# A change to a kernel

A Trainium2 kernel in raw Bass for eight cores. Each change is traced through the code before it is run; then its result is given, and at the end why.

## The inputs

From the reference program:

~~~python
D_MODEL = 1024
BATCH = 2
SEQ = 8192
DEPTH = 1
ATTN_HEADS = 8
HEAD_DIM = 64
ATTN_W = ATTN_HEADS * HEAD_DIM
MOBA_BLOCK = 256
MOBA_TOPK = 3
Q_CHUNK = 64
POOL_GROUPS = 4
POOL_GROUP_W = 128
POOL_W = POOL_GROUPS * POOL_GROUP_W
POOL_WINDOWS = (2, 4, 8, 16)
NUM_BUCKETS = 32
MAX_DISTANCE = 128
D_FF = 2816
CONV_W = 3
EPS = 1e-6
IN_W = 3 * ATTN_W + POOL_W + 2 * D_MODEL
def setup_inputs(seed: int = 0) -> dict:
    key = jax.random.key(seed)
    ks = jax.random.split(key, 20)
    L, D = DEPTH, D_MODEL
    nrm = lambda k, shape, s: jax.random.normal(k, shape, jnp.float32) * s
    return {
        "x": nrm(ks[0], (BATCH, SEQ, D), 1.0),
        "c": nrm(ks[1], (BATCH, D), 1.0),
        "ada_w": nrm(ks[2], (L, D, 6 * D), 0.1 * D ** -0.5),
        "ada_b": nrm(ks[3], (L, 6 * D), 0.02),
        "norm1_g": 1.0 + nrm(ks[4], (L, D), 0.05),
        "w_in": nrm(ks[5], (L, D, IN_W), D ** -0.5),
        "q_norm_g": 1.0 + nrm(ks[6], (L, HEAD_DIM), 0.05),
        "k_norm_g": 1.0 + nrm(ks[7], (L, HEAD_DIM), 0.05),
        "rel_bias": nrm(ks[8], (NUM_BUCKETS, ATTN_HEADS), 0.5),
        "pool_w": nrm(ks[9], (L, POOL_GROUPS, POOL_GROUP_W, POOL_GROUP_W), POOL_GROUP_W ** -0.5),
        "pool_scale": 1.0 + nrm(ks[10], (L, POOL_W), 0.1),
        "w_branch_attn": nrm(ks[11], (L, ATTN_W, D), ATTN_W ** -0.5),
        "w_branch_pool": nrm(ks[12], (L, POOL_W, D), POOL_W ** -0.5),
        "w_out": nrm(ks[13], (L, D, D), D ** -0.5),
        "norm2_g": 1.0 + nrm(ks[14], (L, D), 0.05),
        "w_up": nrm(ks[15], (L, D, 2 * D_FF), D ** -0.5),
        "conv_w": nrm(ks[16], (L, CONV_W, 2 * D_FF), CONV_W ** -0.5),
        "conv_b": nrm(ks[17], (L, 2 * D_FF), 0.02),
        "w_down": nrm(ks[18], (L, D_FF, D), D_FF ** -0.5),
    }
~~~

## The kernel

This version passes the check below. Parts that the changes do not touch are left out, as marked.

~~~python
import numpy as np
import ml_dtypes
from contextlib import ExitStack
import concourse.bass as bass
import concourse.mybir as mybir
from concourse.bass_utils import run_bass_kernel_spmd
F32 = mybir.dt.float32
BF16 = mybir.dt.bfloat16
AF = mybir.ActivationFunctionType
ALU = mybir.AluOpType
AX = mybir.AxisListType
ENGS = ['sync', 'scalar', 'vector', 'gpsimd', 'tensor']
NEG = -30000.0
EPS = 1e-6
NOWN = 16
NHT = 16
SCHED_PHASES = [True, True, True, True, True, True]
QT = NOWN * 128 + NHT
QP = QT + 112
class Op:
    __slots__ = ('eng', 'fn', 'deps', 'flag', 'val', 'sem', 'is_dma', 'dur', 'fin', 'mode', 'force', 'slack', 'bg')
class Prog:
    def __init__(self, nc, stack):
# ... lines 24 to 27 left out
        for e in ['scalar', 'vector', 'gpsimd', 'tensor']:
            self.esem[e] = stack.enter_context(nc.semaphore('es_' + e))
# ... lines 30 to 35 left out
        self.cur_slack = 0.0
        self.extra = None
    def _conf(self, key):
        name, slot = key if isinstance(key, tuple) else (key, None)
        st = self.state.setdefault(name, {})
        if slot is None:
            return name, slot, list(st.keys())
        ks = []
        if slot in st:
            ks.append(slot)
        if None in st:
            ks.append(None)
        return name, slot, ks
    def op(self, eng, fn, reads=(), writes=(), dma=None, dur=0.3, mode=None):
        o = Op()
        o.dur = dur
        o.fin = None
        o.mode = mode
        o.force = None
        o.slack = self.cur_slack
        o.bg = False
        o.eng = eng
        o.fn = fn
        o.deps = []
        o.flag = False
        o.val = None
        o.sem = None
        o.is_dma = dma is not None
        deps = o.deps
        if self.extra is not None:
            deps.append(self.extra)
        for key in reads:
            name, slot, ks = self._conf(key)
            st = self.state[name]
            for k in ks:
                w = st[k][0]
                if w is not None:
                    deps.append(w)
        for key in writes:
            name, slot, ks = self._conf(key)
            st = self.state[name]
            for k in ks:
                w, rd = st[k]
                if w is not None:
                    deps.append(w)
                deps.extend(rd)
        for key in reads:
            name, slot = key if isinstance(key, tuple) else (key, None)
            st = self.state[name]
            if slot not in st:
                st[slot] = [None, []]
            st[slot][1].append(o)
        for key in writes:
            name, slot = key if isinstance(key, tuple) else (key, None)
            st = self.state[name]
            if slot is None:
                st.clear()
            st[slot] = [o, []]
        if dma is not None:
            if dma not in self.dsem:
                self.dsem[dma] = [self.stack.enter_context(self.nc.semaphore('ds_' + dma)), 0, None]
            d = self.dsem[dma]
            if d[2] is not None:
                deps.append(d[2])
            d[1] += 16
            d[2] = o
            o.sem = d[0]
            o.val = d[1]
        self.ops.append(o)
        self.last = o
        return o
    def schedule(self, W=48, LAT=0.35):
        pend = {e: [] for e in ENGS}
# ... lines 109 to 116 left out
        while remaining:
            best = None
            for e in ENGS:
# ... lines 120 to 125 left out
                for o in w:
                    ready = te
                    ok = True
                    sl = o.slack
                    for d in o.deps:
                        f = d.fin
                        if f is None:
                            ok = False
                            break
                        f += (LAT if (d.eng != e or d.is_dma) else 0.15) + sl
                        if f > ready:
                            ready = f
                    if ok and e == 'tensor' and o.mode != pemode[0]:
                        ready = max(ready, te + 0.4)
                    if ok and o.bg:
                        ready = max(ready, te) + 0.25
                    if ok and (best is None or ready < best[0] - 1e-9):
# ... lines 143 to 158 left out
        self.sim_time = max(tnow.values())
    def emit(self, final=False):
        nc = self.nc
        if SCHED_PHASES[self.phase_idx]:
# ... lines 163 to 232 left out
def build_nc():
    nc = bass.Bass("TRN2", target_bir_lowering=False)
    din = lambda n, s, d=F32: nc.dram_tensor(n, list(s), d, kind="ExternalInput").ap()
# ... lines 236 to 244 left out
    traw_d = din("traw", [128, 8, 640])
# ... lines 246 to 258 left out
    wba_d = din("wba", [512, 1024])
# ... lines 260 to 263 left out
    convb_d = din("convb", [128, 44])
    wdown_d = din("wdown", [2816, 1024])
    shiftm_d = din("shiftm", [128, 64])
    out_d = nc.dram_tensor("out", [2048, 1024], F32, kind="ExternalOutput").ap()
    KS = nc.dram_tensor("KS", [8, 64, 8192], BF16, kind="Internal").ap()
    VS = nc.dram_tensor("VS", [8, 128, 64 * 64], BF16, kind="Internal").ap()
    QS = nc.dram_tensor("QS", [8, 64, QT], BF16, kind="Internal").ap()
    SGS = nc.dram_tensor("SGS", [16, 128, QT], BF16, kind="Internal").ap()
    X1S = nc.dram_tensor("X1S", [NOWN, 128, 1024], F32, kind="Internal").ap()
    ARENA_KB = 206
    with ExitStack() as st:
        arena = st.enter_context(nc.sbuf_tensor("arena", [128, ARENA_KB * 256], F32))
        psum = st.enter_context(nc.psum_tensor("psum", [128, 4096], F32))
        a32 = arena
        a16 = arena.bitcast(BF16)
        ps16 = psum.bitcast(BF16)
        P = Prog(nc, st)
        class Alloc:
            def __init__(self, base_kb, limit_kb):
                self.off = int(base_kb * 1024)
                self.limit = int(limit_kb * 1024)
            def __call__(self, shape, dt, parts=128):
                n = 1
                for s in shape:
# ... lines 288 to 299 left out
                return v
        def bank(i, n=512, parts=128, off=0):
            return psum[0:parts, i * 512 + off: i * 512 + off + n]
        def bank16(i, n=1024, parts=128):
            return ps16[0:parts, i * 1024: i * 1024 + n]
        def fs(ap):
            n = 1
            for d in ap.shape[1:]:
                n *= d
            return n
        def rk(n):
            return 32 if n <= 32 else (64 if n <= 64 else 128)
        def edur(eng, n):
            if eng == 'scalar':
                return 0.15 + n / 1150.0
            if eng == 'vector':
                return 0.16 + n / 950.0
            return 0.25 + n / 450.0
        def MM(out, lhsT, rhs, start, stop, R, W):
            d = max(0.07, 0.01 + fs(rhs) / 2350.0)
            if lhsT.dtype == F32:
                d *= 4
            P.op('tensor', lambda e: e.matmul(out, lhsT=lhsT, rhs=rhs, start=start, stop=stop), R, W, dur=d,
                 mode=(rk(lhsT.shape[0]), rk(fs(lhsT)), lhsT.dtype == F32, False))
        def TR(out, in_, ident, R, W):
            P.op('tensor', lambda e: e.transpose(out, in_, ident), R, W, dur=(0.42 if in_.dtype == F32 else 0.12),
                 mode=(rk(in_.shape[0]), rk(fs(in_)), in_.dtype == F32, True))
        def ACT(out, in_, func, R, W, **kw):
            P.op('scalar', lambda e: e.activation(out=out, in_=in_, func=func, **kw), R, W,
                 dur=edur('scalar', fs(in_)) + (0.1 if 'accum_out' in kw else 0.0))
        def DMA(q, out, in_, R, W, sem):
            nb = fs(out) * out.shape[0] * (4 if out.dtype == F32 else 2)
            P.op(q, lambda e: e.dma_start(out=out, in_=in_), R, W, dma=sem, dur=2.0 + nb / 120000.0)
        def TT(eng, out, in0, in1, op, R, W):
            P.op(eng, lambda e: e.tensor_tensor(out=out, in0=in0, in1=in1, op=op), R, W, dur=edur(eng, fs(out)))
        def TS(eng, out, in0, s1, s2, op0, op1, R, W):
            if op1 is None:
                P.op(eng, lambda e: e.tensor_scalar(out=out, in0=in0, scalar1=s1, scalar2=None, op0=op0), R, W,
                     dur=edur(eng, fs(out)))
            else:
                P.op(eng, lambda e: e.tensor_scalar(out=out, in0=in0, scalar1=s1, scalar2=s2, op0=op0, op1=op1), R, W,
                     dur=edur(eng, fs(out)))
        def STT(out, in0, scalar, in1, op0, op1, R, W):
            P.op('vector', lambda e: e.scalar_tensor_tensor(out=out, in0=in0, scalar=scalar, in1=in1, op0=op0, op1=op1), R, W,
                 dur=edur('vector', fs(out)))
        def CP(eng, out, in_, R, W):
            if eng == 'scalar':
                P.op('scalar', lambda e: e.copy(out, in_), R, W, dur=edur(eng, fs(out)))
            else:
                P.op(eng, lambda e: e.tensor_copy(out, in_), R, W, dur=edur(eng, fs(out)))
        def MEMSET(eng, ap, val, W):
            P.op(eng, lambda e: e.memset(ap, val), (), W, dur=edur(eng, fs(ap)))
        def RECIP(out, in_, R, W):
            P.op('vector', lambda e: e.reciprocal(out, in_), R, W, dur=0.08 + 8 * fs(out) / 900.0)
        crr = [0]
        def CDMA(out, in_, W, cast=False):
            crr[0] += 1
            q = 'gpsimd' if cast else 'sync'
            DMA(q, out, in_, (), W, ('cg%d' if cast else 'cs%d') % (crr[0] % 4))
        G = Alloc(0, 34)
# ... lines 360 to 362 left out
        ident_bf = G([128], BF16)
# ... lines 364 to 373 left out
        PA = Alloc(34, 52)
        p_own = PA([NOWN, 512], BF16)
        p_halo = PA([2, 512], BF16)
        attnT = Alloc(52, 85)([8, QT], BF16, parts=64)
        h2T = Alloc(173.5, 206)([8, QT], BF16)
        kmeanT = G([8, 32], BF16)
        T0 = Alloc(52, 200)
        cT = T0([8], F32)
        cact = T0([8], F32)
# ... lines 383 to 459 left out
        def zbank():
            zrr[0] += 1
            return 1 + (zrr[0] % 3)
        def own(wt):
            return wt < 64 and wt % 8 >= 6
        def hT_of(wt):
            if not own(wt):
                return hTs[wt % 2], ('hTs', wt % 2)
            gp, tl = (wt // 8) % 2, wt % 8 - 6
            return hTg[gp][:, :, tl * 128:(tl + 1) * 128], ('hTg%d' % gp, tl)
# ... lines 470 to 489 left out
        def headnorm(zb, dst, dkey, smk, sm):
            ACT(sq, bank(zb), AF.Square, [('ps', zb)], ['sq'])
            P.op('vector', lambda e: e.tensor_reduce(out=sm, in_=sq.rearrange("p (h d) -> p h d", d=64),
                                                      axis=AX.X, op=ALU.add), ['sq'], [smk])
            ACT(sm, sm, AF.Sqrt, [smk], [smk], scale=1.0 / 64.0, bias=epsb)
            RECIP(sm, sm, [smk], [smk])
            TT('vector', dst.rearrange("p (h d) -> p h d", d=64), bank(zb).rearrange("p (h d) -> p h d", d=64),
               sm.unsqueeze(2).to_broadcast([128, 8, 64]), ALU.mult, [('ps', zb), smk], [dkey])
# ... lines 498 to 599 left out
        ACT(kmp, kms, AF.Copy, ['kms', 'gk256'], ['kmp'], scale=gk256)
        kmT4 = kmeanT[0:64].rearrange("p (hp two) b -> p hp two b", two=2)
        DMA('sync', kmT4[:, :, 0, :], kmp[0:64], ['kmp'], [('kmeanT', 0)], 'kmt')
        DMA('sync', kmT4[:, :, 1, :], kmp[64:128], ['kmp'], [('kmeanT', 1)], 'kmt')
        P.emit()
        T2 = Alloc(85, 206)
        Kaug = [T2([8192], BF16, parts=96) for _ in range(2)]
        Vaug = [T2([64, 128], BF16) for _ in range(2)]
        Vld = T2([64 * 64], BF16)
        Qaug = [T2([QP], BF16, parts=96) for _ in range(2)]
        Ttab = T2([8, 640], F32)
        cmask = T2([640], F32)
        rb31 = T2([8], F32)
        validb = T2([17, 32], F32)
        notown = T2([17, 32], BF16)
        shiftm = T2([64], F32)
        gm = T2([17], F32)
        sc_off = T2.off
        PT = [T2([4, 256], BF16) for _ in range(3)]
        tmpS = T2([4, 256], F32)
        sc_end = T2.off
        GA_ = Alloc(sc_off / 1024.0, sc_end / 1024.0)
        gA = GA_([17, 32], F32)
        gB = GA_([17, 32], F32)
        gE = GA_([17, 32], F32)
        Mf = GA_([17, 96], BF16)
        SCK = [('PT', 0), ('PT', 1), ('PT', 2), 'tmpS']
        Osb = [T2([256], F32) for _ in range(2)]
        CDMA(Ttab, traw_d, ['Ttab'])
        CDMA(cmask, cmask_d, ['cmask'])
        CDMA(rb31, rb31_d, ['rb31'])
        CDMA(validb, validb_d, ['validb'])
        CDMA(notown, notown_d, ['notown'])
        CDMA(shiftm, shiftm_d, ['shiftm'])
        for i in range(2):
            CDMA(Kaug[i][64:96], onehot_d, [('Kaug1h', i)])
            MEMSET('gpsimd', Vaug[i][:, :, 64:128], 1.0, [('Vaug1', i)])
            MEMSET('gpsimd', Qaug[i][0:64, QT:QP], 0.0, [('Qaugz', i)])
        hbias = T2([8, 2, 2], F32)
        for h in range(8):
            STT(Ttab[:, h, :], Ttab[:, h, :], rb31[:, h:h + 1], cmask, ALU.subtract, ALU.add,
                ['Ttab', 'rb31', 'cmask'], ['Ttab'])
        for ktl in range(2):
            CP('vector', hbias[:, :, ktl, :], Ttab[:, :, 382 - 128 * ktl: 384 - 128 * ktl], ['Ttab'], ['hbias'])
        srr = [0]
        prr = [0]
        orr = [0]
        mrr = [0]
        def p2_loads(h):
            hbuf = h % 2
            DMA('sync', Kaug[hbuf][0:64], KS[h], ['KS'], [('Kaug', hbuf)], 'ka%d' % hbuf)
            DMA('sync', Vld, VS[h], ['VS'], ['Vld'], 'vld')
            vl3 = Vld.rearrange("p (t d) -> p t d", d=64)
            for qd in range(4):
                CP('vector', Vaug[hbuf][:, qd * 16:(qd + 1) * 16, 0:64], vl3[:, qd * 16:(qd + 1) * 16, :],
                   ['Vld'], [('Vaug', hbuf)])
            DMA('sync', Qaug[hbuf][0:64, 0:QT], QS[h], ['QS'], [('Qaug', hbuf)], 'qa%d' % hbuf)
        def p2_gate_all(h):
            hbuf = h % 2
            nt = 17
            gps = psum[:, 0:nt * 32].rearrange("p (t n) -> p t n", n=32)
            gk = [('ps', 0), ('ps', 1)]
            for ti in range(nt):
                MM(gps[:, ti, :], Qaug[hbuf][0:64, ti * 128:(ti + 1) * 128], kmeanT[0:64, h, :], True, True,
                   [('Qaug', hbuf), ('Qaugz', hbuf), 'kmeanT'], [('ps', ti // 16)])
            m = gm
            mb = m.unsqueeze(2).to_broadcast([128, nt, 32])
            def rmax(src):
                P.op('vector', lambda e: e.tensor_reduce(out=m, in_=src, axis=AX.X, op=ALU.max), SCK, ['gm'],
                     dur=0.15 + nt * 32 / 900.0)
            MEMSET('vector', Mf, 0.0, SCK)
            TT('vector', gA, gps, validb, ALU.add, gk + ['validb'], SCK)
            rmax(gA)
            TT('vector', gE, gA, mb, ALU.is_equal, ['gm'], SCK)
            STT(gB, gE, -2e30, gA, ALU.mult, ALU.add, [], SCK)
            rmax(gB)
            TT('vector', gE, gB, mb, ALU.is_equal, ['gm'], SCK)
            STT(gB, gE, -2e30, gB, ALU.mult, ALU.add, [], SCK)
            rmax(gB)
            TS('vector', m, m, -1e29, None, ALU.max, None, ['gm'], ['gm'])
            TT('vector', gE, gA, mb, ALU.is_ge, ['gm'], SCK)
            TS('vector', gE, gE, 1.0, -NEG, ALU.subtract, ALU.mult, [], SCK)
            TT('vector', Mf[:, :, 64:96], gE, notown, ALU.mult, ['notown'], SCK)
            for ti in range(nt):
                bk = 2 + ti // 8
                TR(ps16[0:96, bk * 1024 + (ti % 8) * 128: bk * 1024 + (ti % 8 + 1) * 128], Mf[:, ti, :], ident_bf,
                   SCK + ['ident_bf'], [('ps', bk)])
            for bk in range(2, 5):
                t_lo, t_hi = (bk - 2) * 8, min(nt, (bk - 1) * 8)
                if t_lo >= nt:
                    continue
                n_ = (t_hi - t_lo) * 128
                CP('vector', Qaug[hbuf][64:96, t_lo * 128: t_hi * 128], ps16[64:96, bk * 1024: bk * 1024 + n_],
                   [('ps', bk)], [('Qmask', hbuf)])
        pending_fin = []
        def p2_halo(h, oi):
            hbuf = h % 2
            Ops = bank(6, 16)
            Kk = [('Kaug', hbuf), ('Kaug1h', hbuf)]
            sp = srr[0] % 3
            srr[0] += 1
            sf = psum[:, sp * 1024: sp * 1024 + 992]
            for kt_ in range(62):
                MM(sf[:, kt_ * 16:(kt_ + 1) * 16], Kaug[hbuf][0:96, kt_ * 128:(kt_ + 1) * 128],
                   Qaug[hbuf][0:96, 2048:2064], True, True,
                   Kk + [('Qaug', hbuf), ('Qmask', hbuf)], [('ps', 2 * sp + kt_ // 32)])
            sk = [('ps', 2 * sp), ('ps', 2 * sp + 1)]
            for sl in range(8):
                v = sf.rearrange("p (k q) -> p k q", q=16)[:, 8 * sl + 4:8 * sl + 6, 2 * sl:2 * sl + 2]
                TT('vector', v, v, hbias[:, h, :, :], ALU.add, sk + ['hbias'], sk)
            pi = prr[0] % 3
            prr[0] += 1
            pf = PT[pi].rearrange("p k q -> p (k q)")
            ACT(pf[:, 0:992], sf, AF.Exp, sk, [('PT', pi)])
            for kt_ in range(62):
                MM(Ops, Vaug[hbuf][:, kt_, :], pf[:, kt_ * 16:(kt_ + 1) * 16], kt_ == 0, kt_ == 61,
                   [('Vaug', hbuf), ('Vaug1', hbuf), ('PT', pi)], [('ps', 6)])
        def p2_chunk(h, ci, hooks):
            hbuf = h % 2
            oi = orr[0] % 2
            orr[0] += 1
            ob = 6
            if ci == 8:
                nq, qc0 = 16, 2048
            else:
                b, nq, q0, qc0 = 4 * ci + 3, 256, 0, ci * 256
            Ops = bank(ob, nq)
            Kk = [('Kaug', hbuf), ('Kaug1h', hbuf)]
            if ci == 8:
                p2_halo(h, oi)
                for gi in sorted(hooks):
                    for fnc in hooks[gi]:
                        fnc(P.last)
            far = list(range(0, b - 1)) if ci < 8 else []
            fgroups = [far[i:i + 2] for i in range(0, len(far), 2)]
            groups = [(fgroups[0], False), ([b - 1, b], True)] + [(g, False) for g in fgroups[1:]] if ci < 8 else []
            npv = sum(2 * len(g) for g, _ in groups)
            pvc = 0
            for gi, (grp, near) in enumerate(groups):
                sp = srr[0] % 3
                srr[0] += 1
                sv = psum[:, sp * 1024:(sp + 1) * 1024].rearrange("p (k q) -> p k q", q=256)
                skeys = [('ps', 2 * sp + i) for i in range(len(grp))]
                for i, n in enumerate(grp):
                    for ktl in range(2):
                        kt_ = 2 * n + ktl
                        MM(sv[:, 2 * i + ktl, 0:nq], Kaug[hbuf][0:96, kt_ * 128:(kt_ + 1) * 128],
                           Qaug[hbuf][0:96, qc0:qc0 + nq], True, True,
                           Kk + [('Qaug', hbuf), ('Qmask', hbuf)], [('ps', 2 * sp + i)])
                pi = prr[0] % 3
                prr[0] += 1
                nk = 2 * len(grp)
                if near:
                    for i, n in enumerate(grp):
                        for ktl in range(2):
                            j0 = q0 + (128 if n == b else 384) - 128 * ktl
                            TT('vector', tmpS[:, 2 * i + ktl, 0:nq], sv[:, 2 * i + ktl, 0:nq],
                               Ttab[:, h, j0:j0 + nq], ALU.add, [('ps', 2 * sp + i), 'Ttab'], ['tmpS'])
                    ACT(PT[pi][:, 0:nk, 0:nq], tmpS[:, 0:nk, 0:nq], AF.Exp, ['tmpS'], [('PT', pi)])
                else:
                    ACT(PT[pi][:, 0:nk, 0:nq], sv[:, 0:nk, 0:nq], AF.Exp, skeys, [('PT', pi)])
                for i, n in enumerate(grp):
                    for ktl in range(2):
                        kt_ = 2 * n + ktl
                        MM(Ops, Vaug[hbuf][:, kt_, :], PT[pi][:, 2 * i + ktl, 0:nq], pvc == 0,
                           pvc == npv - 1, [('Vaug', hbuf), ('Vaug1', hbuf), ('PT', pi)], [('ps', ob)])
                        pvc += 1
                if gi in hooks:
                    for fnc in hooks[gi]:
                        fnc(P.last)
            CP('vector', Osb[oi][:, 0:nq], Ops, [('ps', ob)], [('Osb', oi)])
            def fin1(anchor):
                RECIP(Osb[oi][64:128, 0:nq], Osb[oi][64:128, 0:nq], [('Osb', oi)], [('Osb', oi)])
            def fin2(anchor):
                shp = psum[0:64, 7 * 512: 7 * 512 + nq]
                P.extra = anchor
                P.cur_slack = 1.0
                MM(shp, shiftm, Osb[oi][:, 0:nq], True, True, [('Osb', oi), 'shiftm'], [('ps', 7)])
                P.extra = None
                TT('vector', attnT[0:64, h, qc0:qc0 + nq], Osb[oi][0:64, 0:nq], shp, ALU.mult,
                   [('Osb', oi), ('ps', 7)], [('attnT', h)])
                P.cur_slack = 0.0
            pending_fin.append((fin1, fin2))
        p2_loads(0)
        p2_gate_all(0)
        p2_loads(1)
        for h in range(8):
            for ci in range(9):
                hooks = {}
                if pending_fin:
                    f1, f2 = pending_fin.pop(0)
                    hooks.setdefault(1, []).append(f1)
                    hooks.setdefault(min(5, 2 * ci + 1), []).append(f2)
                p2_chunk(h, ci, hooks)
            if h + 1 < 8:
                p2_gate_all(h + 1)
            if h + 2 < 8:
                p2_loads(h + 2)
        while pending_fin:
            f1, f2 = pending_fin.pop(0)
            f1(None)
            f2(None)
        P.emit()
        T3 = Alloc(85, 173.5)
        Wba = T3([8, 1024], BF16, parts=64)
        Wbp = T3([4, 1024], BF16)
        poolw = T3([4, 128], BF16)
        Wout = T3([8, 1024], BF16)
        Am = T3([16, 128], BF16)
        AH = T3([20, 128], BF16)
        AHH = T3([4, 8], BF16)
# ... lines 811 to 817 left out
        xo = T3([1024], F32)
        x1t = T3([1024], F32)
        tmp3 = T3([1024], F32)
        h2b = T3([1024], BF16)
        junk3 = T3([1024], BF16)
        small3 = T3([16], F32)
        CDMA(Wba, wba_d.rearrange("(h d) c -> d h c", d=64), ['Wba'], cast=True)
        CDMA(Wbp, wbp_d.rearrange("(g p) c -> p g c", p=128), ['Wbp'], cast=True)
        CDMA(poolw, poolw_d, ['poolw'], cast=True)
        CDMA(Wout, wout_d.rearrange("(k p) c -> p k c", p=128), ['Wout'], cast=True)
        CDMA(Am, amat_d, ['Am'])
        CDMA(AH, ah_d, ['AH'])
# ... lines 830 to 832 left out
        def warm(n):
            anchor = P.last
            for _ in range(n):
                P.extra = anchor
                MM(bank(1), Wout[:, 0, 0:128], Wout[:, 1, 0:512], True, True, ['Wout'], [('ps', 1)])
                P.last.bg = True
            P.extra = None
        xorr = [0]
        for (tf, ntl) in chunks:
            halo = tf == 16
            N = 16 if halo else ntl * 128
# ... lines 844 to 868 left out
            for mt in range(8):
                si = mt % 2
                DMA('sync', sgc[si][:, 0, 0:N], SGS[mt, :, tok0:tok0 + N], (), [('sgc', si)], 'sgc%d' % si)
                DMA('sync', sgc[si][:, 1, 0:N], SGS[8 + mt, :, tok0:tok0 + N], (), [('sgc', si)], 'sgc%d' % si)
                ba, bp = 2 + (mt % 2), 4 + (mt % 2)
                for hh in range(8):
                    MM(bank(ba, N), Wba[0:64, hh, mt * 128:(mt + 1) * 128], attnT[0:64, hh, tok0:tok0 + N],
                       hh == 0, hh == 7, ['Wba', 'attnT'], [('ps', ba)])
                for g in range(4):
                    MM(bank(bp, N), Wbp[:, g, mt * 128:(mt + 1) * 128], pool2T[:, g, 0:N], g == 0, g == 3,
                       ['Wbp', 'pool2T'], [('ps', bp)])
                TT('vector', t1[:, 0:N], bank(ba, N), sgc[si][:, 0, 0:N], ALU.mult, [('ps', ba), ('sgc', si)], ['t1'])
                TT('vector', t2[:, 0:N], bank(bp, N), sgc[si][:, 1, 0:N], ALU.mult, [('ps', bp), ('sgc', si)], ['t2'])
                TT('vector', mergedT[:, mt, 0:N], t1[:, 0:N], t2[:, 0:N], ALU.add, ['t1', 't2'], [('mergedT', mt)])
                warm(3)
# ... lines 884 to 964 left out
        for ti in range(NOWN):
# ... lines 966 to 976 left out
        P.emit(final=True)
    return nc
def _t5_bucket_np(d):
    n = np.maximum(d, 0)
    nf = np.maximum(n, 1).astype(np.float32)
    large = 16 + (np.log(nf / np.float32(16)) / np.float32(np.log(128 / 16)) * np.float32(16)).astype(np.int32)
    large = np.minimum(large, 31)
    return np.where(n < 16, n, large)
_NC_CACHE = {}
def kernel(x, c, ada_w, ada_b, norm1_g, w_in, q_norm_g, k_norm_g, rel_bias, pool_w,
# ... lines 987 to 992 left out
    w_branch_attn = f(w_branch_attn)[0]; w_branch_pool = f(w_branch_pool)[0]; w_out = f(w_out)[0]
    norm2_g = f(norm2_g)[0]; w_up = f(w_up)[0]; conv_w = f(conv_w)[0]; conv_b = f(conv_b)[0]; w_down = f(w_down)[0]
    if 'nc' not in _NC_CACHE:
        _NC_CACHE['nc'] = build_nc()
    nc = _NC_CACHE['nc']
    kl = np.arange(128)[:, None]
    jj = np.arange(640)[None, :]
    dd = jj - 128 - kl
    bidx = _t5_bucket_np(dd)
    traw = np.zeros((128, 8, 640), np.float32)
    for h in range(8):
        traw[:, h, :] = np.where(dd >= 0, rel_bias[bidx, h], 0.0)
    cmask = np.where(dd >= 0, 0.0, NEG).astype(np.float32)
    rb31 = np.ascontiguousarray(np.broadcast_to(rel_bias[31][None, :], (128, 8))).astype(np.float32)
    onehot = np.zeros((32, 8192), np.float32)
    for n in range(32):
        onehot[n, n * 256:(n + 1) * 256] = 1.0
    onehot = onehot.astype(ml_dtypes.bfloat16)
    shiftm = np.zeros((128, 64), np.float32)
    shiftm[64 + np.arange(64), np.arange(64)] = 1.0
    wins = [2, 4, 8, 16]
    tp = np.arange(128)[:, None]
    tt = np.arange(128)[None, :]
    A_std = np.zeros((128, 16, 128), np.float32)
    for g, w in enumerate(wins):
        cur = np.where((tt - tp >= 0) & (tt - tp < w), 1.0 / w, 0.0) - (tp == tt)
        prev = np.where((tt + 128 - tp) < w, 1.0 / w, 0.0)
# ... lines 1020 to 1030 left out
    common = {
# ... lines 1032 to 1040 left out
        "wdown": w_down, "shiftm": shiftm,
    }
    A_prev = A_std[96:128, 4:8, :]
    AH = np.zeros((128, 20, 128), np.float32)
    AHH = np.zeros((128, 4, 8), np.float32)
# ... lines 1046 to 1057 left out
    for core in range(8):
# ... lines 1059 to 1069 left out
        for ti in range(16):
# ... lines 1071 to 1093 left out
    for core in range(8):
# ... lines 1095 to 1099 left out
~~~

## The check

Each version is built for the chip and then run in the instruction-level simulator with its race detector on. The run must end, and the outputs must be finite and agree with the reference within bounds. A version can fail by a data race, a semaphore race, a deadlock, NaN or inf, wrong values, a read of memory that it has not written, or a refusal by the build. The simulator fills memory that was never written with NaN and refuses most reads of bytes that still belong to an earlier tile.

## Change 1, to the kernel above

~~~diff
--- before.py
+++ after.py
@@ -132,7 +132,7 @@
                         if f is None:
                             ok = False
                             break
-                        f += (LAT if (d.eng != e or d.is_dma) else 0.15) + sl
+                        f += (LAT if (d.eng != e or d.is_dma) else (0.0 if e == 'tensor' else 0.15)) + sl
                         if f > ready:
                             ready = f
                     if ok and e == 'tensor' and o.mode != pemode[0]:
@@ -263,7 +263,6 @@
     convw_d = din("convw", [128, 3, 44])
     convb_d = din("convb", [128, 44])
     wdown_d = din("wdown", [2816, 1024])
-    shiftm_d = din("shiftm", [128, 64])
     out_d = nc.dram_tensor("out", [2048, 1024], F32, kind="ExternalOutput").ap()
     KS = nc.dram_tensor("KS", [8, 64, 8192], BF16, kind="Internal").ap()
     VS = nc.dram_tensor("VS", [8, 128, 64 * 64], BF16, kind="Internal").ap()
@@ -374,7 +373,7 @@
         PA = Alloc(34, 52)
         p_own = PA([NOWN, 512], BF16)
         p_halo = PA([2, 512], BF16)
-        attnT = Alloc(52, 85)([8, QT], BF16, parts=64)
+        attnT = Alloc(52, 69)([4, QT], BF16)
         h2T = Alloc(173.5, 206)([8, QT], BF16)
         kmeanT = G([8, 32], BF16)
         T0 = Alloc(52, 200)
@@ -602,206 +601,191 @@
         DMA('sync', kmT4[:, :, 0, :], kmp[0:64], ['kmp'], [('kmeanT', 0)], 'kmt')
         DMA('sync', kmT4[:, :, 1, :], kmp[64:128], ['kmp'], [('kmeanT', 1)], 'kmt')
         P.emit()
-        T2 = Alloc(85, 206)
+        T2 = Alloc(69, 206)
         Kaug = [T2([8192], BF16, parts=96) for _ in range(2)]
         Vaug = [T2([64, 128], BF16) for _ in range(2)]
         Vld = T2([64 * 64], BF16)
         Qaug = [T2([QP], BF16, parts=96) for _ in range(2)]
-        Ttab = T2([8, 640], F32)
+        Tnear = T2([8, 640], F32)
         cmask = T2([640], F32)
         rb31 = T2([8], F32)
         validb = T2([17, 32], F32)
         notown = T2([17, 32], BF16)
-        shiftm = T2([64], F32)
         gm = T2([17], F32)
-        sc_off = T2.off
-        PT = [T2([4, 256], BF16) for _ in range(3)]
-        tmpS = T2([4, 256], F32)
-        sc_end = T2.off
-        GA_ = Alloc(sc_off / 1024.0, sc_end / 1024.0)
-        gA = GA_([17, 32], F32)
-        gB = GA_([17, 32], F32)
-        gE = GA_([17, 32], F32)
-        Mf = GA_([17, 96], BF16)
-        SCK = [('PT', 0), ('PT', 1), ('PT', 2), 'tmpS']
-        Osb = [T2([256], F32) for _ in range(2)]
-        CDMA(Ttab, traw_d, ['Ttab'])
+        PT = [T2([6, 256], BF16) for _ in range(3)]
+        gA = T2([17, 32], F32)
+        gB = T2([17, 32], F32)
+        gE = T2([17, 32], F32)
+        Mf = T2([17, 96], BF16)
+        Rden = [T2([256], F32) for _ in range(2)]
+        CDMA(Tnear, traw_d, ['Tnear'])
         CDMA(cmask, cmask_d, ['cmask'])
         CDMA(rb31, rb31_d, ['rb31'])
         CDMA(validb, validb_d, ['validb'])
         CDMA(notown, notown_d, ['notown'])
-        CDMA(shiftm, shiftm_d, ['shiftm'])
         for i in range(2):
             CDMA(Kaug[i][64:96], onehot_d, [('Kaug1h', i)])
-            MEMSET('gpsimd', Vaug[i][:, :, 64:128], 1.0, [('Vaug1', i)])
+            MEMSET('gpsimd', Vaug[i][:, :, 64 - 64 * i:128 - 64 * i], 1.0, [('Vaug1', i)])
             MEMSET('gpsimd', Qaug[i][0:64, QT:QP], 0.0, [('Qaugz', i)])
-        hbias = T2([8, 2, 2], F32)
+        MEMSET('gpsimd', Mf, 0.0, ['Mf'])
         for h in range(8):
-            STT(Ttab[:, h, :], Ttab[:, h, :], rb31[:, h:h + 1], cmask, ALU.subtract, ALU.add,
-                ['Ttab', 'rb31', 'cmask'], ['Ttab'])
-        for ktl in range(2):
-            CP('vector', hbias[:, :, ktl, :], Ttab[:, :, 382 - 128 * ktl: 384 - 128 * ktl], ['Ttab'], ['hbias'])
-        srr = [0]
-        prr = [0]
-        orr = [0]
-        mrr = [0]
+            STT(Tnear[:, h, :], Tnear[:, h, :], rb31[:, h:h + 1], cmask, ALU.subtract, ALU.add,
+                ['Tnear', 'rb31', 'cmask'], ['Tnear'])
         def p2_loads(h):
             hbuf = h % 2
+            vo = 64 * hbuf
+            DMA('sync', Qaug[hbuf][0:64, 0:QT], QS[h], ['QS'], [('Qaug', hbuf)], 'qa%d' % hbuf)
             DMA('sync', Kaug[hbuf][0:64], KS[h], ['KS'], [('Kaug', hbuf)], 'ka%d' % hbuf)
             DMA('sync', Vld, VS[h], ['VS'], ['Vld'], 'vld')
             vl3 = Vld.rearrange("p (t d) -> p t d", d=64)
             for qd in range(4):
-                CP('vector', Vaug[hbuf][:, qd * 16:(qd + 1) * 16, 0:64], vl3[:, qd * 16:(qd + 1) * 16, :],
+                CP('gpsimd', Vaug[hbuf][:, qd * 16:(qd + 1) * 16, vo:vo + 64], vl3[:, qd * 16:(qd + 1) * 16, :],
                    ['Vld'], [('Vaug', hbuf)])
-            DMA('sync', Qaug[hbuf][0:64, 0:QT], QS[h], ['QS'], [('Qaug', hbuf)], 'qa%d' % hbuf)
-        def p2_gate_all(h):
+        def p2_gate(h):
             hbuf = h % 2
-            nt = 17
-            gps = psum[:, 0:nt * 32].rearrange("p (t n) -> p t n", n=32)
-            gk = [('ps', 0), ('ps', 1)]
-            for ti in range(nt):
-                MM(gps[:, ti, :], Qaug[hbuf][0:64, ti * 128:(ti + 1) * 128], kmeanT[0:64, h, :], True, True,
-                   [('Qaug', hbuf), ('Qaugz', hbuf), 'kmeanT'], [('ps', ti // 16)])
-            m = gm
-            mb = m.unsqueeze(2).to_broadcast([128, nt, 32])
-            def rmax(src):
-                P.op('vector', lambda e: e.tensor_reduce(out=m, in_=src, axis=AX.X, op=ALU.max), SCK, ['gm'],
-                     dur=0.15 + nt * 32 / 900.0)
-            MEMSET('vector', Mf, 0.0, SCK)
-            TT('vector', gA, gps, validb, ALU.add, gk + ['validb'], SCK)
-            rmax(gA)
-            TT('vector', gE, gA, mb, ALU.is_equal, ['gm'], SCK)
-            STT(gB, gE, -2e30, gA, ALU.mult, ALU.add, [], SCK)
-            rmax(gB)
-            TT('vector', gE, gB, mb, ALU.is_equal, ['gm'], SCK)
-            STT(gB, gE, -2e30, gB, ALU.mult, ALU.add, [], SCK)
-            rmax(gB)
-            TS('vector', m, m, -1e29, None, ALU.max, None, ['gm'], ['gm'])
-            TT('vector', gE, gA, mb, ALU.is_ge, ['gm'], SCK)
-            TS('vector', gE, gE, 1.0, -NEG, ALU.subtract, ALU.mult, [], SCK)
-            TT('vector', Mf[:, :, 64:96], gE, notown, ALU.mult, ['notown'], SCK)
-            for ti in range(nt):
-                bk = 2 + ti // 8
-                TR(ps16[0:96, bk * 1024 + (ti % 8) * 128: bk * 1024 + (ti % 8 + 1) * 128], Mf[:, ti, :], ident_bf,
-                   SCK + ['ident_bf'], [('ps', bk)])
-            for bk in range(2, 5):
-                t_lo, t_hi = (bk - 2) * 8, min(nt, (bk - 1) * 8)
-                if t_lo >= nt:
-                    continue
-                n_ = (t_hi - t_lo) * 128
-                CP('vector', Qaug[hbuf][64:96, t_lo * 128: t_hi * 128], ps16[64:96, bk * 1024: bk * 1024 + n_],
-                   [('ps', bk)], [('Qmask', hbuf)])
-        pending_fin = []
-        def p2_halo(h, oi):
+            mb = gm.unsqueeze(2).to_broadcast([128, 17, 32])
+            def s1():
+                sp = grr[0] % 2
+                grr[0] += 1
+                gps = psum[:, sp * 1536: sp * 1536 + 544].rearrange("p (t n) -> p t n", n=32)
+                sk = [('ps', 3 * sp), ('ps', 3 * sp + 1)]
+                for ti in range(17):
+                    MM(gps[:, ti, :], Qaug[hbuf][0:64, ti * 128:(ti + 1) * 128], kmeanT[0:64, h, :], True, True,
+                       [('Qaug', hbuf), ('Qaugz', hbuf), 'kmeanT'], [sk[ti // 16]])
+                TT('vector', gA, gps, validb, ALU.add, sk + ['validb'], ['gA'])
+            def rmax(src, key):
+                P.op('vector', lambda e: e.tensor_reduce(out=gm, in_=src, axis=AX.X, op=ALU.max), [key], ['gm'],
+                     dur=0.15 + 17 * 32 / 900.0)
+            def s3():
+                rmax(gA, 'gA')
+                TT('vector', gE, gA, mb, ALU.is_equal, ['gA', 'gm'], ['gE'])
+            def s4():
+                STT(gB, gE, -2e30, gA, ALU.mult, ALU.add, ['gE', 'gA'], ['gB'])
+                rmax(gB, 'gB')
+            def s5():
+                TT('vector', gE, gB, mb, ALU.is_equal, ['gB', 'gm'], ['gE'])
+                STT(gB, gE, -2e30, gB, ALU.mult, ALU.add, ['gE', 'gB'], ['gB'])
+            def s6():
+                rmax(gB, 'gB')
+                TS('vector', gm, gm, -1e29, None, ALU.max, None, ['gm'], ['gm'])
+            def s7():
+                TT('vector', gE, gA, mb, ALU.is_ge, ['gA', 'gm'], ['gE'])
+                TS('vector', gE, gE, 1.0, -NEG, ALU.subtract, ALU.mult, ['gE'], ['gE'])
+            def s8():
+                TT('vector', Mf[:, :, 64:96], gE, notown, ALU.mult, ['gE', 'notown'], ['Mf'])
+            def s9():
+                sp = grr[0] % 2
+                grr[0] += 1
+                for ti in range(17):
+                    bk = 3 * sp + ti // 8
+                    TR(ps16[0:96, bk * 1024 + (ti % 8) * 128: bk * 1024 + (ti % 8 + 1) * 128], Mf[:, ti, :], ident_bf,
+                       ['Mf', 'ident_bf'], [('ps', bk)])
+                CP('vector', Qaug[hbuf][64:96, 0:QP], ps16[64:96, sp * 3072: sp * 3072 + QP],
+                   [('ps', 3 * sp + i) for i in range(3)], [('Qmask', hbuf)])
+            return [s1, s3, s4, s5, s6, s7, s8, s9]
+        grr = [0]
+        orr = [0]
+        def fin(h, oh, qc0, nq):
+            lo = 64 * (h % 2)
+            hi = 64 - lo
+            o = psum[:, 3072 + oh * 512: 3072 + oh * 512 + nq]
+            R = Rden[oh]
+            RECIP(R[lo:lo + 64, 0:nq], o[hi:hi + 64], [('ps', 6 + oh)], [('Rden', oh)])
+            TT('vector', attnT[lo:lo + 64, h // 2, qc0:qc0 + nq], o[lo:lo + 64], R[lo:lo + 64, 0:nq], ALU.mult,
+               [('ps', 6 + oh), ('Rden', oh)], [('attnT', h)])
+        def p2_group(h, units):
             hbuf = h % 2
-            Ops = bank(6, 16)
-            Kk = [('Kaug', hbuf), ('Kaug1h', hbuf)]
-            sp = srr[0] % 3
-            srr[0] += 1
-            sf = psum[:, sp * 1024: sp * 1024 + 992]
+            Kk = [('Kaug', hbuf), ('Kaug1h', hbuf), ('Qaug', hbuf), ('Qmask', hbuf)]
+            sp = grr[0] % 2
+            pi = grr[0] % 3
+            grr[0] += 1
+            for i, (s, n, kind, oh, first, last) in enumerate(units):
+                bk = 3 * sp + i
+                for ktl in range(2):
+                    kt_ = 2 * n + ktl
+                    MM(bank(bk, 256, off=ktl * 256), Kaug[hbuf][0:96, kt_ * 128:(kt_ + 1) * 128],
+                       Qaug[hbuf][0:96, s * 256:(s + 1) * 256], True, True, Kk, [('ps', bk)])
+                if kind == 'own':
+                    TT('vector', bank(bk), bank(bk), Tnear[:, h, 0:512], ALU.add, [('ps', bk), 'Tnear'], [('ps', bk)])
+                elif kind == 'adj':
+                    TT('vector', bank(bk, 128, off=256), bank(bk, 128, off=256), Tnear[:, h, 512:640], ALU.add,
+                       [('ps', bk), 'Tnear'], [('ps', bk)])
+            nu = len(units)
+            ACT(PT[pi].rearrange("p k q -> p (k q)")[:, 0:nu * 512], psum[:, sp * 1536: sp * 1536 + nu * 512], AF.Exp,
+                [('ps', 3 * sp + i) for i in range(nu)], [('PT', pi)])
+            return pi
+        def p2_pv(h, units, pi):
+            hbuf = h % 2
+            for i, (s, n, kind, oh, first, last) in enumerate(units):
+                o = psum[:, 3072 + oh * 512: 3072 + oh * 512 + 256]
+                for ktl in range(2):
+                    MM(o, Vaug[hbuf][:, 2 * n + ktl, :], PT[pi][:, 2 * i + ktl, :], first and ktl == 0, last and ktl == 1,
+                       [('Vaug', hbuf), ('Vaug1', hbuf), ('PT', pi)], [('ps', 6 + oh)])
+                if last:
+                    fin(h, oh, s * 256, 256)
+        def p2_halo(h):
+            hbuf = h % 2
+            Kk = [('Kaug', hbuf), ('Kaug1h', hbuf), ('Qaug', hbuf), ('Qmask', hbuf)]
+            sp = grr[0] % 2
+            pi = grr[0] % 3
+            grr[0] += 1
+            sf = psum[:, sp * 1536: sp * 1536 + 992]
+            sk = [('ps', 3 * sp), ('ps', 3 * sp + 1)]
             for kt_ in range(62):
                 MM(sf[:, kt_ * 16:(kt_ + 1) * 16], Kaug[hbuf][0:96, kt_ * 128:(kt_ + 1) * 128],
-                   Qaug[hbuf][0:96, 2048:2064], True, True,
-                   Kk + [('Qaug', hbuf), ('Qmask', hbuf)], [('ps', 2 * sp + kt_ // 32)])
-            sk = [('ps', 2 * sp), ('ps', 2 * sp + 1)]
+                   Qaug[hbuf][0:96, 2048:2064], True, True, Kk, [sk[kt_ // 32]])
+            tn = Tnear[:, h, 0:512].rearrange("p (k q) -> p k q", q=256)[:, :, 254:256]
             for sl in range(8):
                 v = sf.rearrange("p (k q) -> p k q", q=16)[:, 8 * sl + 4:8 * sl + 6, 2 * sl:2 * sl + 2]
-                TT('vector', v, v, hbias[:, h, :, :], ALU.add, sk + ['hbias'], sk)
-            pi = prr[0] % 3
-            prr[0] += 1
+                TT('vector', v, v, tn, ALU.add, [sk[(8 * sl + 4) // 32], 'Tnear'], [sk[(8 * sl + 4) // 32]])
+            ACT(PT[pi].rearrange("p k q -> p (k q)")[:, 0:992], sf, AF.Exp, sk, [('PT', pi)])
+            return pi
+        def p2_halo_pv(h, pi, oh):
+            hbuf = h % 2
+            o = psum[:, 3072 + oh * 512: 3072 + oh * 512 + 16]
             pf = PT[pi].rearrange("p k q -> p (k q)")
-            ACT(pf[:, 0:992], sf, AF.Exp, sk, [('PT', pi)])
             for kt_ in range(62):
-                MM(Ops, Vaug[hbuf][:, kt_, :], pf[:, kt_ * 16:(kt_ + 1) * 16], kt_ == 0, kt_ == 61,
-                   [('Vaug', hbuf), ('Vaug1', hbuf), ('PT', pi)], [('ps', 6)])
-        def p2_chunk(h, ci, hooks):
-            hbuf = h % 2
-            oi = orr[0] % 2
+                MM(o, Vaug[hbuf][:, kt_, :], pf[:, kt_ * 16:(kt_ + 1) * 16], kt_ == 0, kt_ == 61,
+                   [('Vaug', hbuf), ('Vaug1', hbuf), ('PT', pi)], [('ps', 6 + oh)])
+            fin(h, oh, 2048, 16)
+        p2_loads(0)
+        for st_ in p2_gate(0):
+            st_()
+        pend = None
+        for h in range(8):
+            units = []
+            for s in range(8):
+                oh = orr[0] % 2
+                orr[0] += 1
+                own_b = 4 * s + 3
+                seq = [(0, 'far'), (own_b, 'own'), (own_b - 1, 'adj')] + [(n, 'far') for n in range(1, own_b - 1)]
+                for i, (n, kind) in enumerate(seq):
+                    units.append((s, n, kind, oh, i == 0, i == len(seq) - 1))
+            groups = [units[i:i + 3] for i in range(0, len(units), 3)]
+            hoh = orr[0] % 2
             orr[0] += 1
-            ob = 6
-            if ci == 8:
-                nq, qc0 = 16, 2048
-            else:
-                b, nq, q0, qc0 = 4 * ci + 3, 256, 0, ci * 256
-            Ops = bank(ob, nq)
-            Kk = [('Kaug', hbuf), ('Kaug1h', hbuf)]
-            if ci == 8:
-                p2_halo(h, oi)
-                for gi in sorted(hooks):
-                    for fnc in hooks[gi]:
-                        fnc(P.last)
-            far = list(range(0, b - 1)) if ci < 8 else []
-            fgroups = [far[i:i + 2] for i in range(0, len(far), 2)]
-            groups = [(fgroups[0], False), ([b - 1, b], True)] + [(g, False) for g in fgroups[1:]] if ci < 8 else []
-            npv = sum(2 * len(g) for g, _ in groups)
-            pvc = 0
-            for gi, (grp, near) in enumerate(groups):
-                sp = srr[0] % 3
-                srr[0] += 1
-                sv = psum[:, sp * 1024:(sp + 1) * 1024].rearrange("p (k q) -> p k q", q=256)
-                skeys = [('ps', 2 * sp + i) for i in range(len(grp))]
-                for i, n in enumerate(grp):
-                    for ktl in range(2):
-                        kt_ = 2 * n + ktl
-                        MM(sv[:, 2 * i + ktl, 0:nq], Kaug[hbuf][0:96, kt_ * 128:(kt_ + 1) * 128],
-                           Qaug[hbuf][0:96, qc0:qc0 + nq], True, True,
-                           Kk + [('Qaug', hbuf), ('Qmask', hbuf)], [('ps', 2 * sp + i)])
-                pi = prr[0] % 3
-                prr[0] += 1
-                nk = 2 * len(grp)
-                if near:
-                    for i, n in enumerate(grp):
-                        for ktl in range(2):
-                            j0 = q0 + (128 if n == b else 384) - 128 * ktl
-                            TT('vector', tmpS[:, 2 * i + ktl, 0:nq], sv[:, 2 * i + ktl, 0:nq],
-                               Ttab[:, h, j0:j0 + nq], ALU.add, [('ps', 2 * sp + i), 'Ttab'], ['tmpS'])
-                    ACT(PT[pi][:, 0:nk, 0:nq], tmpS[:, 0:nk, 0:nq], AF.Exp, ['tmpS'], [('PT', pi)])
+            gsteps = p2_gate(h + 1) if h + 1 < 8 else []
+            for gi, grp in enumerate(groups + [None]):
+                if gi == 3 and h + 1 < 8:
+                    p2_loads(h + 1)
+                if grp is not None:
+                    pi = p2_group(h, grp)
                 else:
-                    ACT(PT[pi][:, 0:nk, 0:nq], sv[:, 0:nk, 0:nq], AF.Exp, skeys, [('PT', pi)])
-                for i, n in enumerate(grp):
-                    for ktl in range(2):
-                        kt_ = 2 * n + ktl
-                        MM(Ops, Vaug[hbuf][:, kt_, :], PT[pi][:, 2 * i + ktl, 0:nq], pvc == 0,
-                           pvc == npv - 1, [('Vaug', hbuf), ('Vaug1', hbuf), ('PT', pi)], [('ps', ob)])
-                        pvc += 1
-                if gi in hooks:
-                    for fnc in hooks[gi]:
-                        fnc(P.last)
-            CP('vector', Osb[oi][:, 0:nq], Ops, [('ps', ob)], [('Osb', oi)])
-            def fin1(anchor):
-                RECIP(Osb[oi][64:128, 0:nq], Osb[oi][64:128, 0:nq], [('Osb', oi)], [('Osb', oi)])
-            def fin2(anchor):
-                shp = psum[0:64, 7 * 512: 7 * 512 + nq]
-                P.extra = anchor
-                P.cur_slack = 1.0
-                MM(shp, shiftm, Osb[oi][:, 0:nq], True, True, [('Osb', oi), 'shiftm'], [('ps', 7)])
-                P.extra = None
-                TT('vector', attnT[0:64, h, qc0:qc0 + nq], Osb[oi][0:64, 0:nq], shp, ALU.mult,
-                   [('Osb', oi), ('ps', 7)], [('attnT', h)])
-                P.cur_slack = 0.0
-            pending_fin.append((fin1, fin2))
-        p2_loads(0)
-        p2_gate_all(0)
-        p2_loads(1)
-        for h in range(8):
-            for ci in range(9):
-                hooks = {}
-                if pending_fin:
-                    f1, f2 = pending_fin.pop(0)
-                    hooks.setdefault(1, []).append(f1)
-                    hooks.setdefault(min(5, 2 * ci + 1), []).append(f2)
-                p2_chunk(h, ci, hooks)
-            if h + 1 < 8:
-                p2_gate_all(h + 1)
-            if h + 2 < 8:
-                p2_loads(h + 2)
-        while pending_fin:
-            f1, f2 = pending_fin.pop(0)
-            f1(None)
-            f2(None)
+                    pi = p2_halo(h)
+                if pend is not None:
+                    pend()
+                if grp is not None:
+                    pend = lambda h=h, grp=grp, pi=pi: p2_pv(h, grp, pi)
+                else:
+                    pend = lambda h=h, pi=pi, hoh=hoh: p2_halo_pv(h, pi, hoh)
+                if gi >= 16 and gi % 2 == 0 and gsteps:
+                    gsteps.pop(0)()
+            while gsteps:
+                gsteps.pop(0)()
+        pend()
         P.emit()
-        T3 = Alloc(85, 173.5)
-        Wba = T3([8, 1024], BF16, parts=64)
+        T3 = Alloc(69, 173.5)
+        Wba = T3([4, 1024], BF16)
         Wbp = T3([4, 1024], BF16)
         poolw = T3([4, 128], BF16)
         Wout = T3([8, 1024], BF16)
@@ -821,7 +805,7 @@
         h2b = T3([1024], BF16)
         junk3 = T3([1024], BF16)
         small3 = T3([16], F32)
-        CDMA(Wba, wba_d.rearrange("(h d) c -> d h c", d=64), ['Wba'], cast=True)
+        CDMA(Wba, wba_d.rearrange("(h d) c -> d h c", d=128), ['Wba'], cast=True)
         CDMA(Wbp, wbp_d.rearrange("(g p) c -> p g c", p=128), ['Wbp'], cast=True)
         CDMA(poolw, poolw_d, ['poolw'], cast=True)
         CDMA(Wout, wout_d.rearrange("(k p) c -> p k c", p=128), ['Wout'], cast=True)
@@ -871,9 +855,9 @@
                 DMA('sync', sgc[si][:, 0, 0:N], SGS[mt, :, tok0:tok0 + N], (), [('sgc', si)], 'sgc%d' % si)
                 DMA('sync', sgc[si][:, 1, 0:N], SGS[8 + mt, :, tok0:tok0 + N], (), [('sgc', si)], 'sgc%d' % si)
                 ba, bp = 2 + (mt % 2), 4 + (mt % 2)
-                for hh in range(8):
-                    MM(bank(ba, N), Wba[0:64, hh, mt * 128:(mt + 1) * 128], attnT[0:64, hh, tok0:tok0 + N],
-                       hh == 0, hh == 7, ['Wba', 'attnT'], [('ps', ba)])
+                for hh in range(4):
+                    MM(bank(ba, N), Wba[:, hh, mt * 128:(mt + 1) * 128], attnT[:, hh, tok0:tok0 + N],
+                       hh == 0, hh == 3, ['Wba', 'attnT'], [('ps', ba)])
                 for g in range(4):
                     MM(bank(bp, N), Wbp[:, g, mt * 128:(mt + 1) * 128], pool2T[:, g, 0:N], g == 0, g == 3,
                        ['Wbp', 'pool2T'], [('ps', bp)])
@@ -996,8 +980,8 @@
         _NC_CACHE['nc'] = build_nc()
     nc = _NC_CACHE['nc']
     kl = np.arange(128)[:, None]
-    jj = np.arange(640)[None, :]
-    dd = jj - 128 - kl
+    qq = np.arange(256)[None, :]
+    dd = np.concatenate([qq - kl, qq - 128 - kl, qq[:, 0:128] + 128 - kl], axis=1)
     bidx = _t5_bucket_np(dd)
     traw = np.zeros((128, 8, 640), np.float32)
     for h in range(8):
@@ -1008,8 +992,6 @@
     for n in range(32):
         onehot[n, n * 256:(n + 1) * 256] = 1.0
     onehot = onehot.astype(ml_dtypes.bfloat16)
-    shiftm = np.zeros((128, 64), np.float32)
-    shiftm[64 + np.arange(64), np.arange(64)] = 1.0
     wins = [2, 4, 8, 16]
     tp = np.arange(128)[:, None]
     tt = np.arange(128)[None, :]
@@ -1038,7 +1020,7 @@
         "wba": w_branch_attn, "wbp": w_branch_pool, "wout": w_out, "wup": w_up,
         "convw": np.ascontiguousarray(conv_w.reshape(3, 44, 128).transpose(2, 0, 1)),
         "convb": np.ascontiguousarray(conv_b.reshape(44, 128).T),
-        "wdown": w_down, "shiftm": shiftm,
+        "wdown": w_down,
     }
     A_prev = A_std[96:128, 4:8, :]
     AH = np.zeros((128, 20, 128), np.float32)
~~~

### Trace

**Step 1. Hunks.**
- `schedule`: same-engine latency 0 for tensor; estimate only.
- `shiftm_d`, `shiftm` and the host entry removed.
- `attnT` becomes [128, 4, QT] bf16 at 52–69 KB.
- T2 starts at 69. New `Tnear`, `gA/gB/gE/Mf` (own space), `Rden`, `PT` of 6×256. The ones columns of `Vaug[i]` move with i. `Mf` is zeroed once.
- `p2_loads`: V goes to columns `vo`, copied on gpsimd.
- `p2_gate`: steps s1, s3..s9; scores in banks 3sp and 3sp+1, transposes in banks 3sp..3sp+2; counter `grr`.
- `fin`, `p2_group`, `p2_pv`, `p2_halo`, `p2_halo_pv`: output banks 6+oh; PV deferred through `pend`.
- T3 starts at 69; `Wba` [128, 4, 1024], d=128; branch matmul over 4 head pairs.
- Host `dd` becomes three blocks of 256, 256, 128.

`emit`, `Alloc.__call__` and parts of `schedule` are left out.

**Step 2. Space.** attnT: 4×2064×2 = 16512 ≤ 17408. T2 limit: 137 KB = 140288. Kaug 32768, Vaug 32768, Vld 8192, Qaug 2×2176×2 = 8704, Tnear 20480, cmask 2560, rb31 32, validb 2176, notown 1088, gm 68, PT 3×3072 = 9216, gA/gB/gE 6528, Mf 3264, Rden 2048. Sum 129892, about 10 KB spare. T3 gains 16 KB at its base and `Wba` halves. attnT ends before T2 and T3 begin.

**Step 3. Bias table, own block.** Old offset `j0 = 128 - 128*ktl` with d = j−128−kl gave q−kl for ktl 0 and q−128−kl for ktl 1. New columns 0:256 hold `qq - kl` and 256:512 hold `qq - 128 - kl`. `bank(bk)` has ktl 0 at off 0 and ktl 1 at off 256. The layouts match, and `cmask` is built from the same `dd`.

**Step 4. Adjacent block.** Only `bank(bk, 128, off=256)` (ktl 1, q 0..127) receives `Tnear[:, h, 512:640]`, d = q+128−kl. Is the omitted bias zero? For ktl 0, d = q+256−kl ≥ 129. For ktl 1 with q ≥ 128, d ≥ 129. The bucket function gives 16+int(log(129/16)/log 8 ×16) = 32, clipped to 31. After the `rb31` subtraction the bias is 0, so nothing is lost.

**Step 5. Halo bias.** Old `hbias` ktl 0 took columns 382:384, d = 254−kl, 255−kl; ktl 1 took 254:256, d = 126−kl, 127−kl. New `tn` takes q 254:256 in both blocks: 254−kl and 126−kl. Same values. Key `sk[(8*sl+4)//32]`: sl=3 covers tiles 28, 29 (columns 448..479, first bank); sl=4 covers tiles 36, 37 (second bank). The key names the bank touched.

**Step 6. Heads on partitions.** For even h, V sits in columns 0:64 and ones in 64:128 (`64 - 64*0`), so the numerator is on partitions 0:64; `lo=0, hi=64`. For odd h, ones sit in 0:64, `vo=64`, `lo=64, hi=0`. `attnT[lo:, h//2]` puts row hh×128 + 64(h%2) + d at head 2hh+h%2, which agrees with `(h d) c -> d h c, d=128`. `RECIP` has one input, PSUM at `hi`, writing fp32 SBUF at `lo`, 64 partitions from 0 or 64. The Trainium skill, "VectorE: DVE Perf Modes", compares start partitions of SBUF inputs only for two-input instructions, and models outputs starting in other quadrants. The `TT` in `fin` has one PSUM input and one SBUF input, both at `lo`. A refusal here remains a possibility, not a printed fault.

**Step 7. Group count.** `len(seq)` = own_b+1 = 4s+4, totalling 144 units, 48 groups, and gi=48 is the halo. Gate steps pop at gi = 16, 18, …, 30. So s1 runs after gi=16 and s9 after gi=30, each with `grr[0] += 1`.

**Step 8. PT rotation.** `pi = grr[0] % 3`, and `PT[pi]` is read by `pend()` only after the next group's `ACT` has been traced. Can the next group take the same pi? The prologue leaves grr=2. In head 0, gi=k uses 2+k up to gi=16 (18, pi 0). s1 takes 19; gi=17 uses 20 (pi 2), while the pending PV reads PT[0]. gi=18 uses 21 (pi 0), traced after PV(16) was issued in trip 17, so the write depends on those reads. gi=30 uses 33 (pi 0), s9 takes 34, gi=31 uses 35 (pi 2). The step between consecutive groups is 1 or 2, never 3. At the head boundary `gsteps` is empty: halo uses 52 (pi 1), next gi=0 uses 53 (pi 2). No pending PT is overwritten.

**Step 9. Score banks.** After s1 at sp=1, gi=17 reuses sp=0 like gi=16. Its matmuls write `('ps', bk)` and so depend on the `ACT` of gi=16, which listed those banks as reads. gi=18 writes banks 3..5 after s1's `TT` read `sk`. s9 transposes to `bk*1024 + (ti%8)*128` = sp×3072 + ti×128, contiguous, 2176 = QP elements, and its `CP` lists all three banks. The group `ACT` reads nu×512 = 1536 columns, all written. The in-place `TT` writes fp32, and the `ACT` depends on it.

**Step 10. Output banks.** Each s has at least 4 units, so a group spans at most two s values with opposite oh. `first and ktl == 0` starts the group in a bank used by no other group. The start matmul of s+2 is traced after `fin(s)` and waits on its reads of `('ps', 6+oh)`. Nine `orr` increments per head keep alternation across halo and next head. RECIP and TT are both vector, so no second reader engine touches the bank at once. `Rden` is written over `0:nq` before its read.

**Step 11. Loads.** `p2_loads(h+1)` at gi=3 overwrites the buffers of head h−1. Its last reader, `p2_halo_pv(h-1)`, is traced at gi=0, earlier, and the write of `('Vaug', hbuf)` depends on it. The four gpsimd copies chain through that key; they read SBUF only. The `Vld` DMA waits on the previous copies. `p2_gate(h+1)` only builds closures; s1 reads `Qaug` at gi=16, after the load at gi=3. s9 writes `Qmask` before head h+1 starts.

**Step 12. Gate scratch.** The shared `SCK` keys are replaced by per-buffer keys, each read and write listed: s4 reads gE, gA; s7 reads gA, gm. `Mf` columns 0:64 are zeroed by the gpsimd memset under 'Mf', and s8 writes 'Mf' after it and after earlier transposes. `grr` is assigned before the first step runs. The loop variable `st_` leaves `st` untouched. The removed `P.extra` anchor and slack went with the shift matmul and guarded no data.

**Step 13. Scheduler.** The latency alters only `ready`; the `d.fin is None` test still keeps dependencies ordered. Deferred PV is traced after its producers, so no cycle forms.

**Step 14. Forecast.** No printed line gives a fault. The riskiest new access is the deferred read of `PT[pi]` with a counter shared by the gate steps; the two increments fall at gi=16 and gi=30, so steps stay at 1 or 2. The residual risk is a refusal of the partition-shifted `RECIP` from PSUM. The version should pass.

Verdict before the run: it passes the check (chance of passing: 77 in 100).

### Result

The version passed the check. It also gave the right result on a Trainium2 chip.

## Why change 1 passed

A near version failed with a data race:

~~~text
PsumBankConflict: PSUM bank conflict (core 0): DVE READ(psum) and the earlier PE WRITE(psum) both use PSUM bank 6, partitions 64-95, and nothing orders them: the earlier instruction is PE instruction #3736 and engine DVE is only synchronized with PE instructions through #3732.
Prior Instruction I-9469 :  PE Matmult out=[dt.float32@psum_set+3328:[[4096, 128], [1, 256]]] in=[dt.bfloat16@arena_set+92608:[[105472, 128], [1, 256]], dt.bfloat16@arena_set+53632:[[105472, 128], [1, 128]]] start_tensor_calc=False stop_tensor_calc=False tile_size=(128, 128) tile_position=(0, 0)  update:S[es_tensor]++1
[cut]
~~~

From that version to this one (the hunks that bear on the fault; 2 others are left out):

~~~diff
--- before.py
+++ after.py
@@ -692,9 +689,9 @@
             lo = 64 * (h % 2)
             hi = 64 - lo
-            o = psum[:, 6 * 512 + oh * 256: 6 * 512 + oh * 256 + nq]
+            o = psum[:, 3072 + oh * 512: 3072 + oh * 512 + nq]
             R = Rden[oh]
-            RECIP(R[lo:lo + 64, 0:nq], o[hi:hi + 64], [('O', oh)], [('Rden', oh)])
+            RECIP(R[lo:lo + 64, 0:nq], o[hi:hi + 64], [('ps', 6 + oh)], [('Rden', oh)])
             TT('vector', attnT[lo:lo + 64, h // 2, qc0:qc0 + nq], o[lo:lo + 64], R[lo:lo + 64, 0:nq], ALU.mult,
-               [('O', oh), ('Rden', oh)], [('attnT', h)])
+               [('ps', 6 + oh), ('Rden', oh)], [('attnT', h)])
         def p2_group(h, units):
             hbuf = h % 2
@@ -721,8 +718,8 @@
             hbuf = h % 2
             for i, (s, n, kind, oh, first, last) in enumerate(units):
-                o = psum[:, 6 * 512 + oh * 256: 6 * 512 + oh * 256 + 256]
+                o = psum[:, 3072 + oh * 512: 3072 + oh * 512 + 256]
                 for ktl in range(2):
                     MM(o, Vaug[hbuf][:, 2 * n + ktl, :], PT[pi][:, 2 * i + ktl, :], first and ktl == 0, last and ktl == 1,
-                       [('Vaug', hbuf), ('Vaug1', hbuf), ('PT', pi)], [('O', oh), 'Oord'])
+                       [('Vaug', hbuf), ('Vaug1', hbuf), ('PT', pi)], [('ps', 6 + oh)])
                 if last:
                     fin(h, oh, s * 256, 256)
@@ -746,9 +743,9 @@
         def p2_halo_pv(h, pi, oh):
             hbuf = h % 2
-            o = psum[:, 6 * 512 + oh * 256: 6 * 512 + oh * 256 + 16]
+            o = psum[:, 3072 + oh * 512: 3072 + oh * 512 + 16]
             pf = PT[pi].rearrange("p k q -> p (k q)")
             for kt_ in range(62):
                 MM(o, Vaug[hbuf][:, kt_, :], pf[:, kt_ * 16:(kt_ + 1) * 16], kt_ == 0, kt_ == 61,
-                   [('Vaug', hbuf), ('Vaug1', hbuf), ('PT', pi)], [('O', oh), 'Oord'])
+                   [('Vaug', hbuf), ('Vaug1', hbuf), ('PT', pi)], [('ps', 6 + oh)])
             fin(h, oh, 2048, 16)
         p2_loads(0)
~~~

The easiest place to break was the PV output. `fin` now reads it straight from PSUM on VectorE while TensorE already accumulates the next query block. The Trainium skill, "PSUM — Partial Sum Buffer", gives the rule: two engines on one bank × quadrant collide even at disjoint columns. The message applies the same rule.

The near version put both outputs in bank 6 (`6 * 512 + oh * 256`) under separate keys `('O', oh)`, and `fin` did not list `'Oord'`. So the reads in `fin` for one `oh` were not ordered against matmuls for the other. I-9469 writes 256 columns at 3328 = 6×512 + 256, which is oh=1, with `start_tensor_calc=False`.

The DVE instruction is not printed. It is likely the `RECIP` of `o[hi:hi + 64]` for oh=0 with `hi=64`. The gap from #3732 to #3736 fits four matmuls of the next block following the last matmul of the finished one. The near version on a chip: not run.

This version uses `3072 + oh * 512`, so oh=0 is bank 6 and oh=1 is bank 7, and every access carries `('ps', 6 + oh)`. The key therefore names a whole bank. The next start matmul in that bank depends on the reads in `fin`, and the block in between writes the other bank.

The trace in hindsight. Step 10 decided it: consecutive blocks use opposite `oh`, each in its own bank under `('ps', 6+oh)`. Step 14 named the `PT[pi]` rotation as the riskiest access, while the near version broke on the output banks. The recounts agree: 129892 bytes, 144 units in 48 groups, counter values 18, 20, 33, 35, 52, 53. The result settles the open doubt of step 6: the partition-shifted `RECIP` from PSUM builds and gave the right result on the chip. Step 2 leaves out any padding from `Alloc.__call__`. Step 13, and every claim that a key dependency becomes a wait, rests on `emit` and parts of `schedule`, which are left out.

To carry over. When a PSUM accumulator is double-buffered and read in place by VectorE while TensorE fills the other buffer, check that the two buffers lie in different banks and that the dependency key names the bank, not a column range.
